# A change to a kernel

A Trainium2 kernel in Tile. Each change is traced through the code before it is run; then its result is given, and at the end why.

## The inputs

From the reference program:

~~~python
D_MODEL = 1024
BATCH = 1
SEQ = 256
DEPTH = 2
N_MIXERS = 4
PLE_DIM = 256
ALPHA = (2 * DEPTH) ** 0.25
BETA = (8 * DEPTH) ** -0.25
LN_EPS = 1e-5
RMS_EPS = 1e-6
FOX_HEADS = 16
FOX_HEAD_DIM = D_MODEL // FOX_HEADS
Q_BLOCK = 128
LRU_WIDTH = 1280
LRU_BLOCKS = 10
LRU_BLOCK_DIM = LRU_WIDTH // LRU_BLOCKS
LRU_CONV = 4
LRU_C = 8.0
CONF_KERNEL = 31
GDN_HEADS = 8
GDN_HEAD_DIM = D_MODEL // GDN_HEADS
GDN_CONV = 4
GDN_CHUNK = 64
D_FF = 2816
N_EXPERTS = 8
TOP_K = 2
D_EXPERT = 3584
MOE_BLOCK = 256
N_FOX = len(range(0, DEPTH, N_MIXERS))
N_LRU = len(range(1, DEPTH, N_MIXERS))
N_CONV = len(range(2, DEPTH, N_MIXERS))
N_GDN = len(range(3, DEPTH, N_MIXERS))
N_DENSE = len(range(0, DEPTH, 2))
N_MOE = len(range(1, DEPTH, 2))
kernel_name = "hybrid_fox_rglru_conformer_gdn_moe_trunk"
~~~

The reference program's inputs, by name, type and shape:

~~~text
x: float32 [1, 256, 1024]
p: float32 [2, 1, 256, 256]
ln_mix_g: float32 [2, 1024]
ln_mix_b: float32 [2, 1024]
ln_ffn_g: float32 [2, 1024]
ln_ffn_b: float32 [2, 1024]
ple_w: float32 [2, 256, 1024]
ple_gate_w: float32 [2, 1024, 1024]
fox_w_in: float32 [1, 1024, 3088]
fox_b_f: float32 [1, 16]
fox_w_out: float32 [1, 1024, 1024]
lru_w_in: float32 [1, 1024, 2560]
lru_conv_w: float32 [1, 4, 1280]
lru_conv_b: float32 [1, 1280]
lru_w_a: float32 [1, 10, 128, 128]
lru_b_a: float32 [1, 1280]
lru_w_x: float32 [1, 10, 128, 128]
lru_b_x: float32 [1, 1280]
lru_lambda: float32 [1, 1280]
lru_w_out: float32 [1, 1280, 1024]
cv_w_in: float32 [0, 1024, 2048]
cv_b_in: float32 [0, 2048]
cv_dw_w: float32 [0, 31, 1024]
cv_dw_b: float32 [0, 1024]
cv_ln_g: float32 [0, 1024]
cv_ln_b: float32 [0, 1024]
cv_w_out: float32 [0, 1024, 1024]
cv_b_out: float32 [0, 1024]
gdn_w_in: float32 [0, 1024, 4112]
gdn_conv_w: float32 [0, 4, 3072]
gdn_a_log: float32 [0, 8]
gdn_dt_bias: float32 [0, 8]
gdn_norm_g: float32 [0, 128]
gdn_w_out: float32 [0, 1024, 1024]
ffn_w_gu: float32 [1, 1024, 5632]
ffn_w_down: float32 [1, 2816, 1024]
moe_w_router: float32 [1, 1024, 8]
moe_b_router: float32 [1, 8]
moe_w_gu: float32 [1, 8, 1024, 7168]
moe_w_down: float32 [1, 8, 3584, 1024]
~~~

## The kernel

This version passes the check below. Parts that the changes do not touch are left out, as marked.

~~~python
from contextlib import ExitStack
import concourse.bass as bass
import concourse.tile as tile
from concourse import mybir
from concourse._compat import with_exitstack
F32 = mybir.dt.float32
F32R = mybir.dt.float32r
BF16 = mybir.dt.bfloat16
I32 = mybir.dt.int32
U32 = mybir.dt.uint32
AF = mybir.ActivationFunctionType
ALU = mybir.AluOpType
AX = mybir.AxisListType
PSUM = bass.MemoryType.PSUM
P = 128
S = 256
NT = S // P
D = 1024
KD = D // P
ALPHA = 4 ** 0.25
LN_EPS = 1e-5
HEADS = 16
DH = 64
D_FF = 2816
PLE = 256
LRU_W = 1280
LRU_B = LRU_W // P
N_EXP = 8
D_EXP = 3584
NG = D_EXP // 512
CAP = 128
NEG = -1.0e30
N_RAW = 6
N_PIECE = 4
N_SLAB = 16
LATE_STEP = N_EXP * NG - 1
class Stream:
    def __init__(self, nc, pool, slab):
        self.nc, self.pool, self.slab = nc, pool, slab
        self.todo, self.raws, self.parts = [], [], []
        self.used = 0
        self.limit = None
        self.n_raw, self.n_slab, self.where = N_RAW, 0, []
    def add(self, src, lo=None, loads=1, split=True):
        self.todo.append((src, lo or self.nc.vector, loads, split))
    def room(self, n_raw, n_slab):
        self.n_raw, self.n_slab = n_raw, n_slab
        self.ahead()
    def lend(self, pool, tag):
        self._load_one("lent", pool.tile([P, 2048], F32, tag=tag, name=f"raw{len(self.raws)}", bufs=1))
    def _load_one(self, where="raw", tile_=None):
        i = len(self.raws)
        src, _, loads, _ = self.todo[i]
        m, n = src.shape[1:]
        half = m // 2
        if where == "slab":
            halves, loads = [self.slab([P, half, n]) for _ in range(2)], 2
        else:
            if tile_ is None:
                tile_ = self.pool.tile([P, 2048], F32, tag="raw", name=f"raw{i}", bufs=N_RAW)
# ... lines 61 to 69 left out
    def split_into(self, alloc, n):
        for _ in range(n):
            while len(self.raws) * 2 <= len(self.parts):
                self._load_one()
            self._split_one(alloc)
    def _split_one(self, alloc=None):
        nc, n = self.nc, len(self.parts)
        i, q = divmod(n, 2)
        src, lo_engine, _, split = self.todo[i]
# ... lines 79 to 81 left out
        half = src.shape[1] // 2
        shape = [P, half, src.shape[2]]
        if alloc is None:
            hi = self.pool.tile(shape, F32R, tag="whi", name=f"whi{n}", bufs=N_PIECE)
            lo = self.pool.tile(shape, F32R, tag="wlo", name=f"wlo{n}", bufs=N_PIECE)
# ... lines 87 to 94 left out
    def ahead(self):
        n = len(self.todo)
        while len(self.raws) < n:
            waiting = self.where[self.used + N_PIECE // 2:]
            if waiting.count("raw") < self.n_raw:
                self._load_one()
            elif waiting.count("slab") < self.n_slab:
                self._load_one("slab")
            else:
# ... lines 104 to 109 left out
    def take_raw(self):
        self.ahead()
        halves, self.raws[self.used] = self.raws[self.used], None
        self.used += 1
        return halves
    def take(self):
        self.ahead()
        i = 2 * self.used
        halves = self.parts[i], self.parts[i + 1]
        self.parts[i] = self.parts[i + 1] = None
        half = self.todo[self.used][0].shape[1] // 2
        self.used += 1
        def w(k):
            hi, lo = halves[k // half]
            return hi[:, k % half, :], lo[:, k % half, :]
        return w
@with_exitstack
def hybrid_trunk_kernel(ctx: ExitStack, tc: tile.TileContext, x, p, ln_mix_g, ln_mix_b, ln_ffn_g, ln_ffn_b,
# ... lines 128 to 131 left out
    V, A, T, G = nc.vector, nc.scalar, nc.tensor, nc.gpsimd
    consts = ctx.enter_context(tc.tile_pool(name="consts", bufs=1))
    keep = ctx.enter_context(tc.tile_pool(name="keep", bufs=1))
    wpool = ctx.enter_context(tc.tile_pool(name="wpool", bufs=1))
    ps = ctx.enter_context(tc.tile_pool(name="ps", bufs=1, space=PSUM))
    act = ctx.enter_context(tc.tile_pool(name="act", bufs=1))
    uid = [0]
    def nm(s):
        uid[0] += 1
        return f"{s}_{uid[0]}"
    def bank(tag):
        return ps.tile([P, 512], F32, tag=tag, name=nm(tag), bufs={"acc": 4, "mm": 2, "tr": 2}[tag])
    def slab(shape, dt=F32):
        return act.tile(shape, dt, tag="slab", name=nm("slab"), bufs=N_SLAB)
    def x_tile():
        return keep.tile([P, D], F32, tag="x", name=nm("x"), bufs=4)
    def aux(shape, dt=F32, tag="aux"):
        return keep.tile(shape, dt, tag=tag, name=nm(tag), bufs=1)
    HALF = [slice(0, 512), slice(512, 1024)]
    TOK = [slice(0, P), slice(P, 2 * P)]
    ws = Stream(nc, wpool, slab)
    def cols(w, c, n=256):
        return w[:, c:c + n].rearrange("(k p) n -> p k n", p=P)
    def rows(w, r):
        return w[r:r + 2 * P, :].rearrange("(k p) n -> p k n", p=P)
    def moe_cols(e, up, j, h):
        c = up * D_EXP + 512 * j
        return moe_w_gu[0, e][512 * h:512 * (h + 1), c:c + 512].rearrange("(k p) n -> p k n", p=P)
    def add_ple(i):
        ws.add(rows(ple_w[i], 0), split=False)
    def add_gate(i):
        for c in range(4):
            ws.add(cols(ple_gate_w[i], 256 * c), None if c > 1 else G)
    for g in range(2):
        for part in range(3):
            for c in range(2):
                ws.add(cols(fox_w_in[0], part * D + g * 512 + c * 256), loads=1 if g + part + c else 2)
    for c in range(4):
        ws.add(rows(fox_w_out[0], 256 * c))
    add_ple(0)
    NJ = D_FF // 256
    for j in range(NJ):
        ws.add(cols(ffn_w_gu[0], 256 * j), None if j else G)
        ws.add(cols(ffn_w_gu[0], D_FF + 256 * j))
        if 0 < j < NJ - 1:
# ... lines 177 to 184 left out
    for j in range(5):
        ws.add(rows(lru_w_out[0], 256 * j), None if j else G)
    LAST = N_EXP * NG
    def add_gu(s, up):
        if s < LAST:
            ws.add(moe_cols(s // NG, up, s % NG, 0), None if s + up else G)
            ws.add(moe_cols(s // NG, up, s % NG, 1), None if s + up else G)
    def add_down(s):
        if s:
            e, j = divmod(s - 1, NG)
            ws.add(rows(moe_w_down[0, e], 512 * j))
            ws.add(rows(moe_w_down[0, e], 512 * j + 256), loads=2 if s == LAST else 1)
    add_ple(1)
    for s in range(LAST + 1):
# ... lines 199 to 206 left out
    for tb in range(NT):
        t = x_tile()
        for n in range(2):
            nc.sync.dma_start(t[:, HALF[n]], x[0, TOK[tb], HALF[n]])
        xcur.append(t)
    wf_raw = consts.tile([P, KD, HEADS], F32, name="wf_raw")
    nc.sync.dma_start(wf_raw, fox_w_in[0][:, 3 * D:].rearrange("(k p) n -> p k n", p=P))
    bf = consts.tile([HEADS, 1], F32, name="bf")
    A.dma_start(bf, fox_b_f.rearrange("o h -> h o"))
    diff_i = consts.tile([P, P], I32, name="diff_i")
    G.iota(diff_i, pattern=[[1, P]], base=0, channel_multiplier=-1)
    ident = consts.tile([P, P], F32, name="ident")
    V.tensor_scalar(ident, diff_i, 0.0, None, op0=ALU.is_equal)
    ident_r = consts.tile([P, P], F32R, name="ident_r")
    V.tensor_scalar(ident_r, diff_i, 0.0, None, op0=ALU.is_equal)
    ident_b = consts.tile([P, P], BF16, name="ident_b")
    V.tensor_scalar(ident_b, diff_i, 0.0, None, op0=ALU.is_equal)
    fox = x_tile()
    triu_ones, fzT, cT, ncT = (fox[:, S * i:S * (i + 1)] for i in range(4))
    fzT, cT, ncT = fzT[0:HEADS, :], cT[0:HEADS, :], ncT[0:HEADS, :]
    V.memset(triu_ones, 1.0)
    V.tensor_scalar(triu_ones[:, 0:P], diff_i, 0.0, None, op0=ALU.is_ge)
    before = consts.tile([P, P], BF16, name="before")
    V.tensor_scalar(before, diff_i, 0.0, None, op0=ALU.is_gt)
    ones_b = consts.tile([P, P], BF16, name="ones_b")
    V.memset(ones_b, 1.0)
    maskc = consts.tile([P, P], BF16, name="maskc")
    V.tensor_scalar(maskc, diff_i, 0.0, NEG, op0=ALU.is_gt, op1=ALU.mult)
    slot_i = consts.tile([P, P], I32, name="slot_i")
    G.iota(slot_i, pattern=[[1, P]], base=0, channel_multiplier=0)
    slots = consts.tile([P, P], F32, name="slots")
    V.tensor_copy(slots, slot_i)
    slots1 = consts.tile([P, P], F32, name="slots1")
    V.tensor_scalar_add(slots1, slot_i, 1.0)
    nhalf = consts.tile([P, 1], F32, name="nhalf")
    G.memset(nhalf, -0.5)
    def splits_after(*ins):
        with ExitStack() as st:
            for i in ins:
                st.enter_context(tc.issue_after(i.ins))
            ws.limit = None
            ws.ahead()
    def transposed(get, tb, dst):
        b = bank("tr")
        for k in range(4):
            T.transpose(b[:, k * P:(k + 1) * P], get(k), ident)
        bv = b.rearrange("p (k t) -> p k t", k=4)
        hi, lo = dst
        return (A.copy(hi[:, :, TOK[tb]], bv),
                V.tensor_sub(lo[:, :, TOK[tb]], bv, hi[:, :, TOK[tb]].bitcast(F32)))
    def new_xT():
        return [(slab([P, 4, S], F32R), slab([P, 4, S], F32R)) for _ in range(2)]
    def x_transpose(xt, tb, dst, half=None):
        for h in range(2) if half is None else (half,):
            ins = transposed(lambda k: xt[:, h * 512 + k * P:h * 512 + (k + 1) * P], tb, dst[h])
        return ins
    def mm3(o, lh, ll, rh, rl, first, last):
        T.matmul(o, lh, rh, start=first, stop=False)
        T.matmul(o, lh, rl, start=False, stop=False)
        return T.matmul(o, ll, rh, start=False, stop=last)
    def tok_cols(o, xT, w, tb, k0=0, nk=KD, first=True, last=True):
        for k in range(nk):
            xh, xl = xT[(k0 + k) // 4]
            kk = (k0 + k) % 4
            mm3(o, xh[:, kk, TOK[tb]], xl[:, kk, TOK[tb]], *w(k), first and k == 0, last and k == nk - 1)
    def feat_cols(o, xT, w, c, k0=0, nk=KD, first=True, last=True):
        sl = slice(c * P, (c + 1) * P)
        for k in range(k0, k0 + nk):
            xh, xl = xT[k // 4]
            hi, lo = w(k)
            ins = mm3(o, hi[:, sl], lo[:, sl], xh[:, k % 4, :], xl[:, k % 4, :],
                      first and k == k0, last and k == k0 + nk - 1)
        return ins
    def row_chunks(accs, parts, tb, first, last, by_half=False):
        n_p = len(parts)
        order = [(q, n) for q in range(n_p) for n in range(2)]
        for q, n in sorted(order, key=lambda t: t[1]) if by_half else order:
            yh, yl, w = parts[q]
            for k in range(2):
                hi, lo = w(k)
                mm3(accs[n], yh[:, k, TOK[tb]], yl[:, k, TOK[tb]], hi[:, HALF[n]], lo[:, HALF[n]],
                    first and q == 0 and k == 0, last and q == n_p - 1 and k == 1)
    ln_gb = {}
    def load_ln(key, g, b, tiles=None):
        if tiles is None:
            t = aux([P, 2, D])
            tiles = t[:, 0, :], t[:, 1, :]
        for t, v in zip(tiles, (g, b)):
            nc.sync.dma_start(t, v.rearrange("(o d) -> o d", o=1).broadcast_to([P, D]))
        ln_gb[key] = tiles
    def norm_stats(t, n, st):
        V.bn_stats(st[:, n, :], t[:, HALF[n]])
    def norm_apply(t, st, key):
        g, b = ln_gb[key]
        mv = keep.tile([P, 2], F32, tag="lnmv", name=nm("lnmv"), bufs=2)
        V.bn_aggr(mv, st)
        rstd = keep.tile([P, 1], F32, tag="lnrs", name=nm("lnrs"), bufs=2)
        G.tensor_scalar_add(rstd, mv[:, 1:2], LN_EPS)
        ins = G.tensor_tensor(rstd, rstd, nhalf, op=ALU.pow)
        for ns in HALF:
            V.scalar_tensor_tensor(t[:, ns], t[:, ns], mv[:, 0:1], g[:, ns], op0=ALU.subtract, op1=ALU.mult)
        for ns in HALF:
            V.scalar_tensor_tensor(t[:, ns], t[:, ns], rstd, b[:, ns], op0=ALU.mult, op1=ALU.add)
        return ins
    def new_stats():
        return keep.tile([P, 2, 6], F32, tag="lnst", name=nm("lnst"), bufs=2)
    def residual_norm(accs, xt, key):
        t, st = x_tile(), new_stats()
        for n in range(2):
            V.scalar_tensor_tensor(t[:, HALF[n]], xt[:, HALF[n]], ALPHA, accs[n], op0=ALU.mult, op1=ALU.add)
            norm_stats(t, n, st)
        return t, norm_apply(t, st, key)
    def p_load(i):
        ts = []
        for tb in range(NT):
            t = keep.tile([P, PLE], F32, tag="praw", name=nm("praw"), bufs=2)
            nc.sync.dma_start(t, p[i, 0, TOK[tb], :])
            ts.append(t)
        return ts
    def p_transpose(ts):
        b = bank("tr")
        for tb in range(NT):
            for k in range(2):
                T.transpose(b[:, k * S + tb * P:k * S + (tb + 1) * P], ts[tb][:, k * P:(k + 1) * P], ident)
        t = keep.tile([P, 2, S], F32, tag="pT", name=nm("pT"), bufs=1)
        A.copy(t, b.rearrange("p (k t) -> p k t", k=2))
        return t
    def ple_proj(pT, new):
        w = ws.take_raw()
        r = []
        for tb in range(NT):
            r.append(new())
            for n in range(2):
                b = bank("mm")
                for k in range(2):
                    ins = T.matmul(b, pT[:, k, TOK[tb]], w[k][:, 0, HALF[n]], start=k == 0, stop=k == 1)
                A.copy(r[tb][:, HALF[n]], b)
                yield r, ins
    def ple_gate(xs, xT, ple, new_sg, done, short_end=False):
        for n in range(2):
            w0, w1 = ws.take(), ws.take()
            for tb in range(NT):
                sg = new_sg()
                c0 = 512 * n
                for ws_ in ((w0,), (w1,)) if short_end and n == tb == 1 else ((w0, w1),):
                    b = bank("mm")
                    c1 = c0 + 256 * len(ws_)
                    for i, w in enumerate(ws_):
                        tok_cols(b[:, 256 * i:256 * (i + 1)], xT, w, tb)
                    part = sg[:, c0 - 512 * n:c1 - 512 * n]
                    A.activation(part, b[:, 0:c1 - c0], AF.Sigmoid)
                    V.tensor_mul(part, part, ple[tb][:, c0:c1])
                    V.tensor_add(xs[tb][:, c0:c1], xs[tb][:, c0:c1], part)
                    done(tb, c0, c1)
                    c0 = c1
    def log1p_exp_neg(z, shape, name):
        def t_(s):
            return consts.tile(shape, F32, name=f"{name}_{s}")
        e, d, q, q2, s = t_("e"), t_("d"), t_("q"), t_("q2"), t_("s")
        V.scalar_tensor_tensor(e, z, -1.0, z, op0=ALU.mult, op1=ALU.min)
        A.activation(e, e, AF.Exp)
        V.tensor_scalar_add(d, e, 2.0)
        V.reciprocal(d, d)
        V.tensor_mul(q, e, d)
        V.tensor_mul(q2, q, q)
        V.tensor_scalar(s, q2, 2.0 / 15, 2.0 / 13, op0=ALU.mult, op1=ALU.add)
        for c in (11, 9, 7, 5, 3, 1):
            V.tensor_mul(s, s, q2)
            V.tensor_scalar_add(s, s, 2.0 / c)
        V.tensor_mul(s, s, q)
        return s
    xT = new_xT()
    ins0, ins = [x_transpose(xcur[tb], tb, xT) for tb in range(NT)]
    splits_after(*ins)
    wf_h = consts.tile([P, KD, HEADS], F32R, name="wf_h")
    wf_l = consts.tile([P, KD, HEADS], F32R, name="wf_l")
    with tc.issue_after(ins0[0].ins), tc.issue_after(ins0[1].ins):
        A.copy(wf_h, wf_raw)
        V.tensor_sub(wf_l, wf_raw, wf_h.bitcast(F32))
    fps = bank("tr")
    for k in range(KD):
        xh, xl = xT[k // 4]
        mm3(fps[:HEADS, 0:S], wf_h[:, k, :], wf_l[:, k, :], xh[:, k % 4, :], xl[:, k % 4, :], k == 0, k == KD - 1)
    V.tensor_scalar(fzT, fps[:HEADS, 0:S], bf, None, op0=ALU.add)
    att = ExitStack()
    ap = att.enter_context(tc.tile_pool(name="att", bufs=1))
    def log_forget():
        fz_ps = bank("tr")
        fzv = fz_ps[:, 0:NT * HEADS].rearrange("p (t h) -> p t h", t=NT)
        for tb in range(NT):
            T.transpose(fzv[:, tb, :], fzT[:, TOK[tb]], ident[:HEADS, :HEADS])
        fz = consts.tile([P, NT, HEADS], F32, name="fz")
        V.tensor_copy(fz, fzv)
        l1 = log1p_exp_neg(fz, [P, NT, HEADS], "lf")
        logf = consts.tile([P, NT, HEADS], F32, name="logf")
        V.scalar_tensor_tensor(logf, fz, 0.0, l1, op0=ALU.min, op1=ALU.subtract)
        return logf
    def cumulate(logf):
        cb = bank("tr")
        T.matmul(cb[:HEADS, 0:S], logf[:, 0, :], triu_ones, start=True, stop=False)
        T.matmul(cb[:HEADS, P:S], logf[:, 1, :], triu_ones[:, 0:P], start=False, stop=True)
        V.tensor_copy(cT, cb[:HEADS, 0:S])
        A.mul(ncT, cb[:HEADS, 0:S], -1.0)
    def in_proj(g):
        qk = {"q": [], "k": []}
        for which in "qk":
            for c in range(2):
                t = slab([P, 4, S])
                G.memset(t[64:128, :, :], 0.0)
                G.memset(t[64:66, :, :], 1.0)
                w = ws.take()
                tv = t.rearrange("p (t two) s -> p t two s", two=2)
                b = bank("mm")
                bv = b.rearrange("p (t s) -> p t s", t=2)
                for u in range(2):
                    ins = feat_cols(bv[:, u, :], xT, w, u)
                for two in range(2):
                    src_ps = bv[two * 64:(two + 1) * 64, :, :]
                    if which == "q":
                        A.mul(tv[0:64, :, two, :], src_ps, DH ** -0.5)
                    else:
                        V.tensor_copy(tv[0:64, :, two, :], src_ps)
                qk[which].append(t)
                if g == 0 and which + str(c) == "q1":
                    logf = log_forget()
                if g == 0 and which + str(c) == "k1":
                    with tc.issue_after(ins.ins):
                        cumulate(logf)
        for which, crow, src in (("q", 64, cT), ("k", 65, ncT)):
            for c in range(2):
                h0 = g * 8 + c * 4
                nc.sync.dma_start(qk[which][c][crow:crow + 1, :, :], src[h0:h0 + 4, :])
        vt = slab([P, NT, 512])
        w0, w1 = ws.take(), ws.take()
        for tb in range(NT):
            b = bank("mm")
            tok_cols(b[:, 0:256], xT, w0, tb)
            tok_cols(b[:, 256:512], xT, w1, tb)
            A.copy(vt[:, tb, :], b)
        return qk["q"], qk["k"], vt
    def attend(g, qs, ks, vt, oT):
        for tb in range(NT):
            nk = tb + 1
            hp = 4 // nk
            kw = nk * P
            nmx = ap.tile([P, 8], F32, tag="nmx", name=nm("nmx"), bufs=2)
            ssum = ap.tile([P, 8], F32, tag="ssum", name=nm("ssum"), bufs=2)
            obs = []
            for h0 in range(0, 8, hp):
                if h0 % 4 == 0:
                    obs.append(bank("acc"))
                b = bank("mm")
                bv = b.rearrange("p (h s) -> p h s", h=hp)
                for h in range(hp):
                    hh = h0 + h
                    T.matmul(bv[:, h, :], qs[hh // 4][:, hh % 4, TOK[tb]], ks[hh // 4][:, hh % 4, 0:kw],
                             start=True, stop=False)
                    T.matmul(bv[:, h, kw - P:], ident_b, maskc, start=False, stop=True)
                V.tensor_reduce(nmx[:, h0:h0 + hp], bv, axis=AX.X, op=ALU.max, negate=True)
                pr = ap.tile([P, hp, kw], F32, tag="pr", name=nm("pr"), bufs=3)
                for h in range(hp):
                    A.activation(pr[:, h, :], bv[:, h, :], AF.Exp, bias=nmx[:, h0 + h:h0 + h + 1],
                                 accum_out=ssum[:, h0 + h:h0 + h + 1])
                pb = bank("tr")
                pv = pb.rearrange("p (h k q) -> p h k q", h=hp, k=nk)
                for h in range(hp):
                    for k in range(nk):
                        T.transpose(pv[:, h, k, :], pr[:, h, k * P:(k + 1) * P], ident)
                prT = ap.tile([P, hp, nk, P], F32, tag="prT", name=nm("prT"), bufs=3)
                V.tensor_copy(prT, pv)
                for h in range(hp):
                    hh = h0 + h
                    for k in range(nk):
                        T.matmul(obs[-1][:, (hh % 4) * DH:(hh % 4 + 1) * DH], prT[:, h, k, :],
                                 vt[:, k, hh * DH:(hh + 1) * DH], start=k == 0, stop=k == nk - 1)
            rs = ap.tile([P, 8], F32, tag="rs", name=nm("rs"), bufs=2)
            V.reciprocal(rs, ssum)
            o = oy[:, 2 * g + tb, :]
            ov = o.rearrange("p (h d) -> p h d", d=DH)
            for q, ob in enumerate(obs):
                V.tensor_mul(ov[:, 4 * q:4 * q + 4, :], ob[:, 0:4 * DH].rearrange("p (h d) -> p h d", d=DH),
                             rs[:, 4 * q:4 * q + 4, None].to_broadcast([P, 4, DH]))
            transposed(lambda k: o[:, k * P:(k + 1) * P], tb, oT[g])
    oT = new_xT()
    oy = aux([P, 4, 512], tag="y")
    qkv = in_proj(0)
    p0 = p_load(0)
    load_ln("mix0", ln_mix_g[0], ln_mix_b[0])
    pT = p_transpose(p0)
    attend(0, *qkv, oT)
    chan = consts.tile([80, P], F32, name="chan")
    nc.sync.dma_start(chan[0:40, :], lru_conv_w[0].rearrange("k (c p) -> (k c) p", p=P))
    for n, v in enumerate((lru_conv_b, lru_b_a, lru_b_x, lru_lambda)):
        nc.sync.dma_start(chan[40 + 10 * n:50 + 10 * n, :], v[0].rearrange("(c p) -> c p", p=P))
    b = bank("tr")
    T.transpose(b[:, 0:80], chan, ident[0:80, 0:80])
    ch = consts.tile([P, 80], F32, name="ch")
    V.tensor_copy(ch, b[:, 0:80])
    lam = ch[:, 70:80]
    l1 = log1p_exp_neg(lam, [P, LRU_B], "sp")
    sp8 = consts.tile([P, LRU_B], F32, name="sp8")
    V.tensor_scalar(sp8, lam, -1.0, 0.0, op0=ALU.mult, op1=ALU.max)
    V.tensor_add(sp8, sp8, l1)
    V.tensor_scalar_mul(sp8, sp8, -8.0)
    qkv = in_proj(1)
    attend(1, *qkv, oT)
    att.close()
    def half_parts(yT, c, w):
        hi, lo = yT[c // 2]
        k = 2 * (c % 2)
        return hi[:, k:k + 2, :], lo[:, k:k + 2, :], w
    def accumulators():
        return [[bank("acc") for _ in range(2)] for _ in range(NT)]
    accs = accumulators()
    for c in range(2):
        part = half_parts(oT, c, ws.take())
        for tb in range(NT):
            row_chunks(accs[tb], [part], tb, c == 0, False)
    ws.limit = 2 * ws.used + 5
    parts = [half_parts(oT, c, ws.take()) for c in (2, 3)]
    xT = new_xT()
    x1 = []
    for tb in range(NT):
        row_chunks(accs[tb], parts, tb, False, True, tb == 1)
        t, ins = residual_norm(accs[tb], xcur[tb], "mix0")
        x1.append(t)
        x_transpose(x1[tb], tb, xT)
    splits_after(ins)
    for ple, _ in ple_proj(pT, lambda: slab([P, D])):
        pass
    load_ln("ffn0", ln_ffn_g[0], ln_ffn_b[0])
    wr_raw = consts.tile([P, KD, N_EXP], F32, name="wr_raw")
    nc.sync.dma_start(wr_raw, moe_w_router[0].rearrange("(k p) n -> p k n", p=P))
    br = consts.tile([N_EXP, 1], F32, name="br")
    nc.sync.dma_start(br, moe_b_router.rearrange("o e -> e o"))
    wax = []
    for c in range(0, LRU_B, 4):
        n = min(4, LRU_B - c)
        t = slab([P, 2, 4, P])
        for k, w in enumerate((lru_w_a, lru_w_x)):
            nc.sync.dma_start(t[:, k, 0:n, :], w[0][c:c + n].rearrange("n i j -> i n j"))
        wax.append(t)
    ff = ExitStack()
    fp = ff.enter_context(tc.tile_pool(name="ff", bufs=1))
    accs = accumulators()
    sy = aux([P, 4, 2, S], tag="y")
    def ff_up(j):
        wg, wu = ws.take(), ws.take()
        hh = fp.tile([P, 2, S], F32R, tag="hh", name=nm("hh"), bufs=3)
        hl = fp.tile([P, 2, S], F32R, tag="hl", name=nm("hl"), bufs=3)
        for c in range(2):
            b = bank("mm")
            feat_cols(b[:, 0:S], xT, wg, c)
            feat_cols(b[:, S:2 * S], xT, wu, c)
            sl = sy[:, j % 4, c, :]
            A.activation(sl, b[:, 0:S], AF.Silu)
            V.tensor_mul(sl, sl, b[:, S:2 * S])
            A.copy(hh[:, c, :], sl)
            V.tensor_sub(hl[:, c, :], sl, hh[:, c, :].bitcast(F32))
        return hh, hl
    def ff_up_by_block():
        wg, wu = ws.take(), ws.take()
        hh = fp.tile([P, 2, S], F32R, tag="hh", name=nm("hh"), bufs=3)
        hl = fp.tile([P, 2, S], F32R, tag="hl", name=nm("hl"), bufs=3)
        for tb in range(NT):
            b = bank("mm")
            tok_cols(b[:, 0:S], xT, wg, tb)
            tok_cols(b[:, S:2 * S], xT, wu, tb)
            sl = sy[:, 0, tb, :]
            A.activation(sl, b[:, 0:S], AF.Silu)
            V.tensor_mul(sl, sl, b[:, S:2 * S])
            bt = bank("tr")
            for c in range(2):
                T.transpose(bt[:, c * P:(c + 1) * P], sl[:, c * P:(c + 1) * P], ident)
            bv = bt[:, 0:S].rearrange("p (c t) -> p c t", c=2)
            A.copy(hh[:, :, TOK[tb]], bv)
            V.tensor_sub(hl[:, :, TOK[tb]], bv, hh[:, :, TOK[tb]].bitcast(F32))
        return hh, hl
    held = ff_up_by_block()
    for j in range(1, NJ):
        h_new = ff_up(j)
        if j < NJ - 1:
            part = (*held, ws.take())
            for tb in range(NT):
                row_chunks(accs[tb], [part], tb, j == 1, False)
            held = h_new
    parts = [(*held, ws.take()), (*h_new, ws.take())]
    ws.split_into(slab, 3)
    xT = new_xT()
    x2 = []
    for tb in range(NT):
        row_chunks(accs[tb], parts, tb, False, True, tb == 1)
        t, ins = residual_norm(accs[tb], x1[tb], "ffn0")
        x2.append(t)
        x_transpose(x2[tb], tb, xT)
    ff.close()
    load_ln("mix1", ln_mix_g[1], ln_mix_b[1])
    xT3 = new_xT()
    ple_gate(x2, xT, ple, lambda: slab([P, 512]), lambda tb, c0, _: x_transpose(x2[tb], tb, xT3, c0 // 512))
    xT = xT3
    pT = p_transpose(p_load(1))
    lru = ExitStack()
    lp = lru.enter_context(tc.tile_pool(name="lru", bufs=1))
    GRP = [range(0, 4), range(4, 8), range(8, 10)]
    def blocks():
        t = [slab([P, 4, S]) for _ in range(3)]
        return t, [t[c // 4][:, c % 4, :] for c in range(LRU_B)]
    ut, us = blocks()
# ... lines 615 to 617 left out
    def scans(q):
        n = len(GRP[q])
        V.tensor_mul(it[q][:, 0:n, :], it[q][:, 0:n, :], rt[q][:, 0:n, :])
        for c in GRP[q]:
            V.tensor_tensor_scan(rs_[c], us[c], is_[c], 0.0, op0=ALU.mult, op1=ALU.add)
    def gates(c):
        b = bank("tr")
        T.matmul(b[:, 0:S], wax[c // 4][:, 0, c % 4, :], us[c], start=True, stop=True)
        T.matmul(b[:, S:2 * S], wax[c // 4][:, 1, c % 4, :], us[c], start=True, stop=True)
        A.activation(rs_[c], b[:, 0:S], AF.Sigmoid, bias=ch[:, 50 + c:51 + c])
        sig.append(A.activation(is_[c], b[:, S:2 * S], AF.Sigmoid, bias=ch[:, 60 + c:61 + c]))
        G.tensor_mul(is_[c], is_[c], us[c])
        V.tensor_scalar_mul(rs_[c], rs_[c], sp8[:, c:c + 1])
    for j in range(5):
        w = ws.take()
        if j == 0:
            bv = [bank("acc")[:, 0:S] for _ in range(2)]
            for k0 in (0, 4):
                for t in range(2):
                    feat_cols(bv[t], xT, w, t, k0, 4, k0 == 0, k0 == 4)
        else:
            b = bank("mm")
            bv = [b[:, 0:S], b[:, S:2 * S]]
            for t in range(2):
                feat_cols(bv[t], xT, w, t)
        for t in range(2):
            c = 2 * j + t
            u = us[c]
            A.activation(u, bv[t], AF.Identity, bias=ch[:, 40 + c:41 + c], scale=ch[:, 30 + c:31 + c])
            for k in range(3):
                sh = 3 - k
                V.scalar_tensor_tensor(u[:, sh:], bv[t][:, 0:S - sh], ch[:, 10 * k + c:10 * k + c + 1], u[:, sh:],
                                       op0=ALU.mult, op1=ALU.add)
        for c in {2: (0, 1), 3: (2, 3), 4: (4, 5, 6, 7)}.get(j, ()):
            gates(c)
    gate_ps = []
    for j, tag in enumerate(("acc", "mm", "mm", "tr", "tr")):
        w = ws.take()
        b = bank(tag)
        for t in range(2):
# ... lines 658 to 662 left out
        if j in (1, 2):
            with tc.issue_after(sig[-1].ins):
                for q, grp in ((0, GRP[0]),) if j == 1 else ((1, GRP[1]), (2, GRP[2])):
                    n = len(grp)
                    u, m = ut[q][:, 0:n, :], rt[q][:, 0:n, :]
                    A.activation(u, m, AF.Exp)
                    sq = slab([P, 4, S])
                    sig.append(A.activation(sq[:, 0:n, :], m, AF.Tanh, scale=-1.0))
                    G.tensor_mul(m, u, u)
                    V.scalar_tensor_tensor(m, m, 1.0, sq[:, 0:n, :], op0=ALU.add, op1=ALU.mult)
        if j == 3:
            with tc.issue_after(sig[-1].ins):
                for q, grp in enumerate(GRP):
                    n = len(grp)
                    m = rt[q][:, 0:n, :]
                    sq_i = A.activation(m, m, AF.Sqrt)
            scans(0)
    ws.room(N_RAW - 2, 3)
    accs = accumulators()
    parts = []
    yy = aux([P, 2, 2, 2, S], F32R, tag="y")
    for j in range(5):
        yh, yl = yy[:, j % 2, 0, :, :], yy[:, j % 2, 1, :, :]
        ge = lp.tile([P, 2, S], F32, tag="ge", name=nm("ge"), bufs=2)
        gv = gate_ps[j].rearrange("p (t s) -> p t s", t=2)
        with tc.issue_after(sq_i.ins):
            A.activation(ge, gv, AF.Gelu_apprx_tanh)
        for t in range(2):
            V.tensor_mul(ge[:, t, :], ge[:, t, :], rs_[2 * j + t])
        A.copy(yh, ge)
        V.tensor_sub(yl, ge, yh.bitcast(F32))
        if j < 2:
            scans(j + 1)
        if j == 2:
            ws.room(N_RAW - 2, 6)
        if j == 3:
            ws.limit = 2 * ws.used + 5
        parts.append((yh, yl, ws.take()))
        if j < 3:
            for tb in range(NT):
                row_chunks(accs[tb], parts, tb, j == 0, False)
            parts = []
    lru.close()
    mp = ctx.enter_context(tc.tile_pool(name="moe", bufs=1))
    def persist(shape, dt, name):
        return consts.tile(shape, dt, name=name)
# ... lines 709 to 714 left out
    def route_logits(tb):
        x3T = aux([P, KD, P], tag="y") if tb else keep.tile([P, KD, P], F32, tag="x", name=nm("x3T"), bufs=4)
        for h in range(2):
            b = bank("tr")
            for k in range(4):
                t_i = T.transpose(b[:, k * P:(k + 1) * P], x3[tb][:, h * 512 + k * P:h * 512 + (k + 1) * P], ident)
            bv = b.rearrange("p (k t) -> p k t", k=4)
            evac.append((V.tensor_copy if h else A.copy)(x3T[:, 4 * h:4 * h + 4, :], bv))
        lgT_ps = bank("tr")
        for k in range(KD):
            T.matmul(lgT_ps[0:N_EXP, 0:P], wr_raw[:, k, :], x3T[:, k, :], start=k == 0, stop=k == KD - 1)
        lgT = consts.tile([N_EXP, P], F32, tag="lgT", name=nm("lgT"), bufs=2)
        V.tensor_scalar(lgT, lgT_ps[0:N_EXP, 0:P], br, None, op0=ALU.add)
        lg_ps = bank("tr")
        return lg_ps, t_i, T.transpose(lg_ps[:, 0:N_EXP], lgT, ident[0:N_EXP, 0:N_EXP])
    def route(tb, lg_ps):
        def small(s, w=N_EXP, dt=F32):
            return consts.tile([P, w], dt, tag=s, name=nm(s), bufs=2)
        lg = small("lg")
        V.tensor_copy(lg, lg_ps[:, 0:N_EXP])
        mx, ix, ixf = small("mx"), small("ix", dt=U32), small("ixf")
        V.max(mx, lg)
        V.max_index(ix, mx, lg)
        V.tensor_copy(ixf, ix)
# ... lines 739 to 744 left out
        if tb:
            T.matmul(o, ones_b, sel[:, 0, :], start=True, stop=False)
        T.matmul(o, before, sel[:, tb, :], start=tb == 0, stop=True)
        V.scalar_tensor_tensor(posm[:, tb, :], o, 1.0, self32[:, tb, :], op0=ALU.add, op1=ALU.mult)
        def weights():
            w1, w2 = small("w1", 1), small("w2", 1)
            V.tensor_sub(w2, mx[:, 1:2], mx[:, 0:1])
            A.activation(w2, w2, AF.Exp)
            V.tensor_scalar_add(w1, w2, 1.0)
            V.reciprocal(w1, w1)
            V.tensor_mul(w2, w2, w1)
            V.tensor_scalar_mul(s1, s1, w1)
            V.scalar_tensor_tensor(wt[:, tb, :], s2, w2, s1, op0=ALU.mult, op1=ALU.add)
        return weights
    pos_ps = bank("mm")
    wts, lgs, evac = [], [], []
    for tb in range(NT):
        row_chunks(accs[tb], parts, tb, False, True, tb == 1)
        t, ins = residual_norm(accs[tb], x2[tb], "mix1")
        x3.append(t)
        if tb:
            splits_after(ins)
            steps = ple_proj(pT, x_tile)
            for _ in range(3):
                ple, last = next(steps)
            with tc.issue_after(last.ins):
                lgs.append(route_logits(1))
            with tc.issue_after(lgs[1][1].ins):
                wts.append(route(0, lgs[0][0]))
            with tc.issue_after(lgs[1][2].ins):
                next(steps)
            wts.append(route(1, lgs[1][0]))
        else:
            lgs.append(route_logits(0))
    ws.lend(keep, "aux")
    ws.lend(keep, "y")
    def split_x3(after=()):
        r = []
        for tb in range(NT):
            t = [slab([P, D], F32R) for _ in range(2)]
            with ExitStack() as st:
                for i in after if tb else ():
                    st.enter_context(tc.issue_after(i.ins))
                A.copy(t[0], x3[tb])
                (V if tb else G).tensor_sub(t[1], x3[tb], t[0].bitcast(F32))
            r.append(t)
        return r
    x3s = split_x3(evac[2:])
    def one_hots():
        t = mp.tile([P, NT, 2 * CAP], F32R, tag="sl", name=nm("oh"), bufs=2)
        return [t[:, tb, :] for tb in range(NT)]
    def gather(e0):
        oh = one_hots()
        for tb, t in enumerate(oh):
# ... lines 799 to 801 left out
        xe = [wpool.tile([P, 2, KD, CAP], F32R, tag="raw", name=nm("xe"), bufs=N_RAW) for _ in range(2)]
# ... lines 803 to 812 left out
        for e in range(2):
# ... lines 814 to 817 left out
            t = mp.tile([P, S], F32R, tag="ohT", name=nm("ohT"), bufs=4)
# ... lines 819 to 821 left out
    def moe_gu_half(o, xe, k0):
        w = ws.take()
        for k in range(4):
            mm3(o, xe[:, 0, k0 + k, :], xe[:, 1, k0 + k, :], *w(k), k0 + k == 0, k0 + k == KD - 1)
    def moe_up(xe, sl):
        ub = bank("mm")
        moe_gu_half(ub, xe, 0)
        moe_gu_half(ub, xe, 4)
        V.tensor_mul(sl, sl, ub)
        return sl
    def moe_h_transpose(h, last=False):
# ... lines 833 to 838 left out
        else:
            hT = mp.tile([P, 4, P], F32R, tag="hT", name=nm("hT"), bufs=1)
            hTl = mp.tile([P, 4, P], F32R, tag="hTl", name=nm("hTl"), bufs=1)
        bv = b.rearrange("p (k t) -> p k t", k=4)
# ... lines 843 to 845 left out
    def moe_down(y, hT, hTl, j):
        ch_ = [ws.take()]
        for c in range(2):
            for k in range(2):
                hi, lo = ch_[c](k)
                for n in range(2):
                    mm3(y[n], hT[:, 2 * c + k, :], hTl[:, 2 * c + k, :], hi[:, HALF[n]], lo[:, HALF[n]],
                        j == 0 and c == 0 and k == 0, j == NG - 1 and c == 1 and k == 1)
            if c == 0:
                ch_.append(ws.take())
    def moe_split(y):
        r = []
        yy = aux([P, 2, 2, 512], F32R, tag="y")
        for n in range(2):
            yh, yl = yy[:, n, 0, :], yy[:, n, 1, :]
            A.copy(yh, y[n])
            V.tensor_sub(yl, y[n], yh.bitcast(F32))
            r.append((yh, yl))
        return r
    def moe_combine(e, tb, ohT, ys):
        for n, (yh, yl) in enumerate(ys):
            b = bank("acc")
            T.matmul(b, ohT[:, TOK[tb]], yl, start=True, stop=False)
            T.matmul(b, ohT[:, TOK[tb]], yh, start=False, stop=True)
            V.scalar_tensor_tensor(acc[tb][:, HALF[n]], b, wt[:, tb, e:e + 1], acc[tb][:, HALF[n]],
                                   op0=ALU.mult, op1=ALU.add)
    def late_expert(lt, big, e):
        xe, y, w0, w1, h, hT, oh = big
        for tb in range(NT):
            pz = lt.tile([P, 1], F32, tag="pz", name=nm("pz"), bufs=2)
# ... lines 876 to 906 left out
        for tb in range(NT):
# ... lines 908 to 915 left out
    def value(c):
        return nc.values_load(cnt[0:1, c:c + 1], min_val=0, max_val=S,
                              skip_runtime_bounds_check_because="an expert gets at most all tokens")
    def late_experts():
        big = [x_tile() for _ in range(2)]
        ty = aux([P, 4, 512], tag="y")
        big += [ty[:, i, :] for i in range(4)]
        big.append([t[:, 0:CAP] for t in one_hots()])
        with tc.tile_pool(name="late", bufs=1) as lt:
            with tc.If(value(N_EXP) > CAP):
                for e in range(N_EXP):
                    with tc.If(value(e) > CAP):
                        late_expert(lt, big, e)
# ... lines 929 to 934 left out
    for tb in range(NT):
# ... lines 936 to 939 left out
    for s in range(LAST + 1):
# ... lines 941 to 964 left out
        if s < LAST:
            moe_gu_half(gb, xe, 4)
            sl = mp.tile([P, 512], F32, tag="sl", name=nm("sl"), bufs=2)
# ... lines 968 to 982 left out
    for tb in range(NT):
# ... lines 984 to 987 left out
        ins = norm_apply(acc[tb], st, "ffn1")
# ... lines 989 to 991 left out
    def store(tb, c0, c1):
        nc.sync.dma_start(out[0, TOK[tb], c0:c1], acc[tb][:, c0:c1])
    ple_gate(acc, xT, ple, lambda: mp.tile([P, 512], F32, tag="sl", name=nm("sg"), bufs=2), store, True)
_INS = ["x", "p", "ln_mix_g", "ln_mix_b", "ln_ffn_g", "ln_ffn_b", "ple_w", "ple_gate_w", "fox_w_in", "fox_b_f",
# ... lines 996 to 998 left out
_OUTS = [((1, S, D), "float32")]
def kernel(**inputs):
# ... lines 1001 to 1007 left out
    for name in _INS:
        a = _np.ascontiguousarray(inputs[name])
        arrays[f"in_{name}_dram"] = a
        args.append(nc.dram_tensor(f"in_{name}_dram", a.shape, _mybir.dt.from_np(a.dtype), kind="ExternalInput").ap())
    for i, (shape, dtype) in enumerate(_OUTS):
        dt = _mybir.dt.from_np(_np.dtype(dtype))
        args.append(nc.dram_tensor(f"out_{i}_dram", shape, dt, kind="ExternalOutput").ap())
# ... lines 1015 to 1020 left out
~~~

## The check

Each version is built for the chip and then run in the instruction-level simulator with its race detector on. The run must end, and the outputs must be finite and agree with the reference within bounds. A version can fail by a data race, a semaphore race, a deadlock, NaN or inf, wrong values, a read of memory that it has not written, or a refusal by the build. The simulator fills memory that was never written with NaN and refuses most reads of bytes that still belong to an earlier tile. Tile gives a tile its slot at its first write; tiles of one tag take their slots in the order in which the code first writes them, while other ready work may be reordered; a deadlock over slots is found when the kernel is built.

## Change 1, to the kernel above

~~~diff
--- before.py
+++ after.py
@@ -407,93 +407,122 @@
         T.matmul(cb[:HEADS, P:S], logf[:, 1, :], triu_ones[:, 0:P], start=False, stop=True)
         V.tensor_copy(cT, cb[:HEADS, 0:S])
         A.mul(ncT, cb[:HEADS, 0:S], -1.0)
-    def in_proj(g):
-        qk = {"q": [], "k": []}
-        for which in "qk":
+    def in_proj(g, tag, qkv):
+        q, k, v = qkv
+        for which, ts in (("q", q), ("k", k)):
             for c in range(2):
                 t = slab([P, 4, S])
                 G.memset(t[64:128, :, :], 0.0)
                 G.memset(t[64:66, :, :], 1.0)
                 w = ws.take()
                 tv = t.rearrange("p (t two) s -> p t two s", two=2)
-                b = bank("mm")
+                b = bank(tag)
                 bv = b.rearrange("p (t s) -> p t s", t=2)
                 for u in range(2):
                     ins = feat_cols(bv[:, u, :], xT, w, u)
+                    if u == 0:
+                        yield ins
                 for two in range(2):
                     src_ps = bv[two * 64:(two + 1) * 64, :, :]
                     if which == "q":
                         A.mul(tv[0:64, :, two, :], src_ps, DH ** -0.5)
                     else:
                         V.tensor_copy(tv[0:64, :, two, :], src_ps)
-                qk[which].append(t)
+                ts.append(t)
                 if g == 0 and which + str(c) == "q1":
                     logf = log_forget()
                 if g == 0 and which + str(c) == "k1":
                     with tc.issue_after(ins.ins):
                         cumulate(logf)
-        for which, crow, src in (("q", 64, cT), ("k", 65, ncT)):
-            for c in range(2):
-                h0 = g * 8 + c * 4
-                nc.sync.dma_start(qk[which][c][crow:crow + 1, :, :], src[h0:h0 + 4, :])
+                if g:
+                    crow, src = (64, cT) if which == "q" else (65, ncT)
+                    h0 = g * 8 + c * 4
+                    nc.sync.dma_start(t[crow:crow + 1, :, :], src[h0:h0 + 4, :])
+                yield ins
+        if g == 0:
+            for ts, crow, src in ((q, 64, cT), (k, 65, ncT)):
+                for c in range(2):
+                    nc.sync.dma_start(ts[c][crow:crow + 1, :, :], src[4 * c:4 * c + 4, :])
         vt = slab([P, NT, 512])
+        v.append(vt)
         w0, w1 = ws.take(), ws.take()
         for tb in range(NT):
-            b = bank("mm")
+            b = bank(tag)
             tok_cols(b[:, 0:256], xT, w0, tb)
             tok_cols(b[:, 256:512], xT, w1, tb)
-            A.copy(vt[:, tb, :], b)
-        return qk["q"], qk["k"], vt
-    def attend(g, qs, ks, vt, oT):
-        for tb in range(NT):
+            yield A.copy(vt[:, tb, :], b)
+    def attend(g, qkv):
+        qs, ks, (vt,) = qkv
+        groups = [(tb, h0, 4 // (tb + 1)) for tb in range(NT) for h0 in range(0, 8, 4 // (tb + 1))]
+        n_g = len(groups)
+        nmx, ssum, obs, pr, prT = {}, {}, {}, {}, {}
+        def scores(i):
+            tb, h0, hp = groups[i]
+            kw = (tb + 1) * P
+            if h0 == 0:
+                nmx[tb] = ap.tile([P, 8], F32, tag="nmx", name=nm("nmx"), bufs=2)
+                ssum[tb] = ap.tile([P, 8], F32, tag="ssum", name=nm("ssum"), bufs=2)
+            b = bank("mm")
+            bv = b.rearrange("p (h s) -> p h s", h=hp)
+            for h in range(hp):
+                hh = h0 + h
+                T.matmul(bv[:, h, :], qs[hh // 4][:, hh % 4, TOK[tb]], ks[hh // 4][:, hh % 4, 0:kw],
+                         start=True, stop=False)
+                T.matmul(bv[:, h, kw - P:], ident_b, maskc, start=False, stop=True)
+            V.tensor_reduce(nmx[tb][:, h0:h0 + hp], bv, axis=AX.X, op=ALU.max, negate=True)
+            pr[i] = ap.tile([P, hp, kw], F32, tag="pr", name=nm("pr"), bufs=3)
+            for h in range(hp):
+                A.activation(pr[i][:, h, :], bv[:, h, :], AF.Exp, bias=nmx[tb][:, h0 + h:h0 + h + 1],
+                             accum_out=ssum[tb][:, h0 + h:h0 + h + 1])
+        def transposes(i):
+            tb, h0, hp = groups[i]
             nk = tb + 1
-            hp = 4 // nk
-            kw = nk * P
-            nmx = ap.tile([P, 8], F32, tag="nmx", name=nm("nmx"), bufs=2)
-            ssum = ap.tile([P, 8], F32, tag="ssum", name=nm("ssum"), bufs=2)
-            obs = []
-            for h0 in range(0, 8, hp):
-                if h0 % 4 == 0:
-                    obs.append(bank("acc"))
-                b = bank("mm")
-                bv = b.rearrange("p (h s) -> p h s", h=hp)
-                for h in range(hp):
-                    hh = h0 + h
-                    T.matmul(bv[:, h, :], qs[hh // 4][:, hh % 4, TOK[tb]], ks[hh // 4][:, hh % 4, 0:kw],
-                             start=True, stop=False)
-                    T.matmul(bv[:, h, kw - P:], ident_b, maskc, start=False, stop=True)
-                V.tensor_reduce(nmx[:, h0:h0 + hp], bv, axis=AX.X, op=ALU.max, negate=True)
-                pr = ap.tile([P, hp, kw], F32, tag="pr", name=nm("pr"), bufs=3)
-                for h in range(hp):
-                    A.activation(pr[:, h, :], bv[:, h, :], AF.Exp, bias=nmx[:, h0 + h:h0 + h + 1],
-                                 accum_out=ssum[:, h0 + h:h0 + h + 1])
-                pb = bank("tr")
-                pv = pb.rearrange("p (h k q) -> p h k q", h=hp, k=nk)
-                for h in range(hp):
-                    for k in range(nk):
-                        T.transpose(pv[:, h, k, :], pr[:, h, k * P:(k + 1) * P], ident)
-                prT = ap.tile([P, hp, nk, P], F32, tag="prT", name=nm("prT"), bufs=3)
-                V.tensor_copy(prT, pv)
-                for h in range(hp):
-                    hh = h0 + h
-                    for k in range(nk):
-                        T.matmul(obs[-1][:, (hh % 4) * DH:(hh % 4 + 1) * DH], prT[:, h, k, :],
-                                 vt[:, k, hh * DH:(hh + 1) * DH], start=k == 0, stop=k == nk - 1)
-            rs = ap.tile([P, 8], F32, tag="rs", name=nm("rs"), bufs=2)
-            V.reciprocal(rs, ssum)
-            o = oy[:, 2 * g + tb, :]
-            ov = o.rearrange("p (h d) -> p h d", d=DH)
-            for q, ob in enumerate(obs):
-                V.tensor_mul(ov[:, 4 * q:4 * q + 4, :], ob[:, 0:4 * DH].rearrange("p (h d) -> p h d", d=DH),
-                             rs[:, 4 * q:4 * q + 4, None].to_broadcast([P, 4, DH]))
-            transposed(lambda k: o[:, k * P:(k + 1) * P], tb, oT[g])
-    oT = new_xT()
+            pb = bank("tr")
+            pv = pb.rearrange("p (h k q) -> p h k q", h=hp, k=nk)
+            for h in range(hp):
+                for k in range(nk):
+                    T.transpose(pv[:, h, k, :], pr[i][:, h, k * P:(k + 1) * P], ident)
+            prT[i] = ap.tile([P, hp, nk, P], F32, tag="prT", name=nm("prT"), bufs=3)
+            V.tensor_copy(prT[i], pv)
+        def sums(i):
+            tb, h0, hp = groups[i]
+            nk = tb + 1
+            if h0 == 0:
+                obs[tb] = bank("acc")
+            for h in range(hp):
+                hh = h0 + h
+                for k in range(nk):
+                    T.matmul(obs[tb][:, hh * DH:(hh + 1) * DH], prT[i][:, h, k, :],
+                             vt[:, k, hh * DH:(hh + 1) * DH], start=k == 0, stop=k == nk - 1)
+            if h0 + hp == 8:
+                rs = ap.tile([P, 8], F32, tag="rs", name=nm("rs"), bufs=2)
+                V.reciprocal(rs, ssum[tb])
+                o = oy[:, 2 * g + tb, :]
+                V.tensor_mul(o.rearrange("p (h d) -> p h d", d=DH), obs[tb].rearrange("p (h d) -> p h d", d=DH),
+                             rs[:, :, None].to_broadcast([P, 8, DH]))
+                transposed(lambda k: o[:, k * P:(k + 1) * P], tb, oT[g])
+        for i in range(n_g + 2):
+            if i < n_g:
+                scores(i)
+            yield
+            if 1 <= i <= n_g:
+                transposes(i - 1)
+            if i >= 2:
+                sums(i - 2)
+    def weave(main, others):
+        for _ in main:
+            next(others, None)
+    oT = [(slab([P, 4, S], F32R), slab([P, 4, S], F32R))]
     oy = aux([P, 4, 512], tag="y")
-    qkv = in_proj(0)
+    qkv = [], [], []
+    for _ in in_proj(0, "mm", qkv):
+        pass
     p0 = p_load(0)
     load_ln("mix0", ln_mix_g[0], ln_mix_b[0])
     pT = p_transpose(p0)
-    attend(0, *qkv, oT)
+    qkv1 = [], [], []
+    proj1 = in_proj(1, "acc", qkv1)
+    weave(attend(0, qkv), proj1)
     chan = consts.tile([80, P], F32, name="chan")
     nc.sync.dma_start(chan[0:40, :], lru_conv_w[0].rearrange("k (c p) -> (k c) p", p=P))
     for n, v in enumerate((lru_conv_b, lru_b_a, lru_b_x, lru_lambda)):
@@ -508,20 +537,28 @@
     V.tensor_scalar(sp8, lam, -1.0, 0.0, op0=ALU.mult, op1=ALU.max)
     V.tensor_add(sp8, sp8, l1)
     V.tensor_scalar_mul(sp8, sp8, -8.0)
-    qkv = in_proj(1)
-    attend(1, *qkv, oT)
-    att.close()
+    for _ in proj1:
+        pass
+    oT.append((slab([P, 4, S], F32R), slab([P, 4, S], F32R)))
     def half_parts(yT, c, w):
         hi, lo = yT[c // 2]
         k = 2 * (c % 2)
         return hi[:, k:k + 2, :], lo[:, k:k + 2, :], w
     def accumulators():
         return [[bank("acc") for _ in range(2)] for _ in range(NT)]
-    accs = accumulators()
-    for c in range(2):
-        part = half_parts(oT, c, ws.take())
+    accs = []
+    def out_proj():
+        half = [half_parts(oT, c, ws.take()) for c in range(2)]
         for tb in range(NT):
-            row_chunks(accs[tb], [part], tb, c == 0, False)
+            accs.append([bank("acc") for _ in range(2)])
+            for c in range(2):
+                row_chunks(accs[tb], [half[c]], tb, c == 0, False)
+                yield
+    outp = out_proj()
+    weave(attend(1, qkv1), outp)
+    for _ in outp:
+        pass
+    att.close()
     ws.limit = 2 * ws.used + 5
     parts = [half_parts(oT, c, ws.take()) for c in (2, 3)]
     xT = new_xT()
~~~

### Trace

**Step 1, inventory by hunk.**
- `in_proj` becomes a generator with parameters `g, tag, qkv`. It appends into passed lists, draws its PSUM bank from `bank(tag)`, yields twice per q/k tile and once per `vt` block, and for `g` = 1 issues the row DMA per tile.
- `attend` becomes a generator over six groups with stages `scores`, `transposes`, `sums`. Tags touched are "mm", "tr", "acc", "nmx", "ssum", "pr", "prT", "rs". `obs` becomes one "acc" bank of 512 columns per token block instead of two half-used ones.
- `weave` is new. `oT` starts with one pair of slabs. `in_proj(0)` is drained on "mm"; `in_proj(1, "acc", ...)` is woven into `attend(0)`.
- After the `chan` block, `proj1` is drained and `oT` gets its second pair.
- `out_proj` is a generator that takes two weights and allocates "acc" banks per token block. It is woven into `attend(1)`; `att.close()` moves after it.

**Step 2, yield counts.** `groups` for tb=0 has hp=4, h0 = 0, 4; for tb=1 it has hp=2, h0 = 0, 2, 4, 6. So `n_g` = 6, and `range(n_g + 2)` gives 8 yields. `proj1` has 4 × 2 + 2 = 10 yields. Eight are used in the weave, and `for _ in proj1: pass` runs the two `vt` blocks before `attend(1, qkv1)` unpacks `(vt,)`. Closed: `qkv1[2]` has exactly one element by then.

**Step 3, the row DMAs.** For `g` = 1, is `cT`/`ncT` written before `src[h0:h0 + 4, :]`? `cumulate(logf)` is traced at "k1" of g=0, and `in_proj(0)` is drained first. The memset of `t[64:66]` precedes the DMA on the same tile, so Tile orders them. For g=0 the DMAs still come after both loops. The rows are 64 and 65, and h0 is 8 or 12. Closed.

**Step 4, slabs.** `xT` holds 4, `oT[0]` 2, `qkv` 5 and `qkv1` 5, a sum of 16 against `N_SLAB = 16`. The second `oT` pair is first written in `attend(1)`. By then the five g=0 tiles and the old `xT` have had their last readers traced. The following `new_xT()` needs 4 and finds the rest of those nine. The stream asks for no slab here, since `n_slab` starts at 0. No shortage arises.

**Step 5, SBUF rotation in `attend`.** At trip i the order is `scores(i)`, `transposes(i-1)`, `sums(i-2)`. `pr[i]` is read one trip later, so two are live of three. `prT[i]` is written at trip i+1 and read at trip i+2, after `prT[i+1]` is written, so two are live of three. `nmx` and `ssum` have one tile per token block with two slots; `ssum[0]` is last read in `sums(1)` at i=3 while `ssum[1]` was allocated at i=2. All fit.

**Step 6, one `obs` bank for eight heads.** Columns are `hh * DH`, up to 512 fp32 = 2 KiB, one bank. Does a head's `start=k == 0` hurt an earlier head? The Trainium skill's PSUM page says a first matmul clears bits over the whole bank, not data, and each head's k=0, k=1 pair is finished before the next head starts. Finished sums stay readable. `V.tensor_mul` has one PSUM input (`obs[tb]`) and one SBUF input (`rs`), which the same page allows. Closed.

**Step 7, "acc" during the first weave.** Bufs are 4. First writes, in code order:
- i=0: q0.
- i=2: q1, then `obs[0]` in `sums(0)`.
- i=4: k0, then `obs[1]` in `sums(2)`. That is the fifth, and q0 was evacuated by `A.mul` at i=1.
- i=6: k1, the sixth; q1 was evacuated at i=3.
- The two `vt` banks follow after `obs` is drained.

Each needed slot is released by work earlier in the code. No cycle.

**Step 8, weight order and pieces.** `proj1` takes six weights in queue order, then `out_proj` takes c = 0, 1, then c = 2, 3 follow. The order matches `ws.add`. `out_proj` holds two weights (four pieces) at once. The later splits wait for the matmuls of both blocks, which need only `oT[0]` and their accumulators. The bodies of `_split_one` and `ahead` are partly left out, so nothing is rested on them.

**Step 9, "acc" during the second weave.** Question: do `out_proj`'s accumulators leave banks for `attend(1)`? By hand:
- i=0: `scores(0)`, yield. First `next(outp)`: two takes, `accs.append([bank("acc") for _ in range(2)])` for tb=0, then `row_chunks` for c=0 writes both banks. Two banks are held.
- i=1: `scores(1)`, yield. Second `next`: tb=0, c=1, no new bank. Then `transposes(0)`.
- i=2: `scores(2)`, yield. Third `next`: tb=1, two more "acc" banks, and `row_chunks` for c=0 writes `accs[1][0]` and `accs[1][1]`. Four banks are held. Then `transposes(1)` and `sums(0)` with h0 = 0: `obs[tb] = bank("acc")`, a fifth tile on a tag with `"acc": 4`.

Who releases one of the four? These accumulators are started with `c == 0` and `last` False. Their remaining accessors are `row_chunks(accs[tb], parts, tb, False, True, tb == 1)` and then `residual_norm(accs[tb], ...)`, whose `V.scalar_tensor_tensor` is the last read. That `parts` is `half_parts(oT, c, ...)` for c in (2, 3), which selects `oT[1]`.

Who writes `oT[1]`? Only `transposed(..., tb, oT[g])` with g=1, inside `sums`, from `oy`, which is computed from `obs[tb]`. So `obs[0]` waits for a bank of `accs`, `accs` waits for `oT[1]`, and `oT[1]` waits for `obs[0]`.

**Step 10, can reordering avoid it?** The first writes of one tag keep code order: `accs[0]` pair, `accs[1]` pair, `obs[0]`. Nothing blocks the first four: `oT[0]` is complete from `attend(0)`, the weights come from the stream, and the earlier "acc" users are all drained. The four slots therefore fill before `obs[0]` may be written. Even the `accs[0]` pair cannot be released early, because both halves of its last chunks read `oT[1]`. The removed code put `accs = accumulators()` after `attend(1, *qkv, oT)`, when `obs` was already drained; the new order lost that.

**Step 11, remaining places.** `att.close()` comes after both generators end, so the "att" tiles are not used after closing. `half_parts` is defined before `out_proj` first runs. The `chan` block uses a "tr" bank and `ch`, untouched by the move. No further fault shows.

**Step 12, weighing.** One fault is found, and it holds on every schedule that keeps the first-write order of "acc": five tiles are needed from four banks, with a circular release. The build's slot allocation should meet it before any simulated access. The forecast is a deadlock found when the kernel is built.

Verdict before the run: it deadlocks (chance of passing: 3 in 100).

### Result

The version deadlocked.

~~~text
DeadlockException: Deadlock detected!
Tile aux_142_1589 (needed by I-1590, InstDMACopy from kernel.py::295) is waiting for a slot of tag 'aux' of pool 'keep' (bufs=1); all of that tag's slots are held by aux_31_618.
Tile acc_100_1325 (needed by I-1326, InstMatmult from kernel.py::495) is waiting for a slot of tag 'acc' of pool 'ps' (bufs=4); all of that tag's slots are held by acc_86_1245, acc_87_1246, acc_96_1304, acc_97_1305.
Tile whi34_1563 (needed by I-1565, InstTensorCopy from kernel.py::90) is waiting for a slot of tag 'whi' of pool 'wpool' (bufs=4); all of that tag's slots are held by whi28_1237, whi29_1241, whi30_1441, whi31_1445.
Tile mm_140_1581 (needed by I-1582, InstMatmult from kernel.py::342) is waiting for a slot of tag 'mm' of pool 'ps' (bufs=2); all of that tag's slots are held by mm_137_1572, mm_138_1576.
Tile raw22_1449 (needed by I-1450, InstDMACopy from kernel.py::64) is waiting for a slot of tag 'raw' of pool 'wpool' (bufs=6); all of that tag's slots are held by raw16_959, raw17_1086, raw18_1096, raw19_1225, raw20_1235, raw21_1439.
If the tiles on a line above must be live at the same time, raise bufs= for their tag or give some of them another tag.
  line 1052, in kernel: with _tile.TileContext(nc) as tc:
~~~

## Trying a fix

Steps 9 and 10 found this: acc_100_1325 is `obs[0]`, and the held acc_86_1245, acc_87_1246, acc_96_1304 and acc_97_1305 are the two `accs` pairs. Only the first pair may open during the weave; the second must follow `obs[1]`.

~~~diff
--- before.py
+++ after.py
@@ -556,5 +556,5 @@
                 yield
     outp = out_proj()
-    weave(attend(1, qkv1), outp)
+    weave(attend(1, qkv1), (next(outp) for _ in range(2)))
     for _ in outp:
         pass
~~~

Two `accs` banks plus `obs[0]` and `obs[1]` make four. The second pair is then written after `attend(1)` and takes the banks that `obs` releases, which needs no later work. The new risk is that the pieces of c = 0 and 1 stay held until then, so the next splits wait; `attend(1)` needs none of them. A second fault hidden behind the first in the later code is the main doubt. Chance of passing: 88 in 100.

The patched version passed the check.

The run confirms that the build orders the patched version and that its outputs agree; it was not run on a chip. The patch cures the fault, but six of the weave's eight calls now find nothing, so block 1's chunks are no longer woven into `attend(1)`. "Only the first pair may open during the weave" is too strict: `obs[1]` is first written at i=4, and `accs[1][0]` could even precede it. No other printed place needs mending.

## Why change 1 failed

A tag's slots are given in code order of the first writes, as the check's description says, and there are `bufs` of them, so tiles that cannot be released before a later tile of the tag is written and finished must leave that tile a slot. Before the change, `accumulators()` stood after `attend(1, *qkv, oT)`, so both blocks' `obs` were drained before any accumulator opened.

On a chip. The build stops while the instructions are being ordered, so no program exists and nothing reaches a chip.

The trace in hindsight. The forecast was right, and for the real cause. Step 9 decided it, and step 10 closed the escape through reordering. Recounted: six groups, eight weave yields, ten yields of `proj1`, 16 slabs, two live `pr` and `prT` of three, and in step 7 six "acc" tiles through i=6; all agree with the code. Step 8 rested on nothing from the left-out `_split_one` and `ahead`, and said so. The failing build did not settle the closings on slabs, row DMAs and bank clearing; the patched version keeps those lines and passed, though no run tested any of them alone.

To carry over. When two loops are interleaved over one tag, count the tag's tiles in first-write order trip by trip, and for each holder ask whether its last reader depends on the tile still waiting for a slot; if that is so for every holder, the build cannot order the kernel.
